# A change to a kernel

A Trainium2 kernel in raw Bass. Each change is traced through the code before it is run; then its result is given, and at the end why.

## The inputs

From the reference program:

~~~python
D_MODEL = 1024
BATCH = 1
SEQ = 128
DEPTH = 1
DEC_BATCH = 1
DEC_SEQ = 512
PAST_LEN = 128
GRID_W = 64
HEAD_DIM = 64
NA_HEADS = D_MODEL // (2 * HEAD_DIM)
DIFF_HEADS = D_MODEL // (4 * HEAD_DIM)
NA_WIDTH = NA_HEADS * HEAD_DIM
DIFF_WIDTH = DIFF_HEADS * 2 * HEAD_DIM
MIX_WIDTH = NA_WIDTH + DIFF_WIDTH
QKV_WIDTH = 3 * NA_WIDTH + 3 * DIFF_WIDTH
NA_WIN_H = 8
NA_WIN_W = 16
N_EXPERTS = 16
EC_CAPACITY_FACTOR = 2
D_FF = int(math.ceil(8 * D_MODEL / 3 / 128)) * 128
ROPE_THETA = 10000.0
Q_BLOCK = 128
NORM_EPS = 1e-5
NEG_INF = -1e30
DEEPNORM_ALPHA = (2.0 * DEPTH) ** 0.25
DEEPNORM_BETA = (8.0 * DEPTH) ** -0.25
kernel_name = "hybrid_na_diffattn_ec_moe_dit_step"
~~~

The reference program's inputs, by name, type and shape:

~~~text
x_prompt: float32 [1, 128, 1024]
x_sample: float32 [1, 512, 1024]
cache_na_k: float32 [1, 1, 8, 128, 64]
cache_na_v: float32 [1, 1, 8, 128, 64]
cache_diff_k: float32 [1, 1, 4, 2, 128, 64]
cache_diff_v: float32 [1, 1, 4, 128, 128]
c: float32 [1, 1024]
c_ctx: float32 [1024]
w_ada: float32 [1, 1024, 6144]
b_ada: float32 [1, 6144]
w_in: float32 [1, 1024, 3072]
w_out: float32 [1, 1024, 1024]
na_rel_bias: float32 [1, 8, 15, 31]
lambda_q1: float32 [1, 64]
lambda_k1: float32 [1, 64]
lambda_q2: float32 [1, 64]
lambda_k2: float32 [1, 64]
subln_g: float32 [1, 128]
ln1_g: float32 [1, 1024]
ln1_b: float32 [1, 1024]
ln2_g: float32 [1, 1024]
ln2_b: float32 [1, 1024]
w_router: float32 [1, 1024, 16]
w_gate: float32 [1, 16, 1024, 2816]
w_up: float32 [1, 16, 1024, 2816]
w_down: float32 [1, 16, 2816, 1024]
~~~

## The kernel

This version passes the check below. Parts that the changes do not touch are left out, as marked.

~~~python
import math
from contextlib import ExitStack
import numpy as np
import concourse.bass as bass
from concourse import mybir
from concourse.alu_op_type import AluOpType as ALU
F32 = mybir.dt.float32
F32R = mybir.dt.float32r
U32 = mybir.dt.uint32
ACT = mybir.ActivationFunctionType
AX_X = mybir.AxisListType.X
P = 128
D = 1024
KT = D // P
HALF_K = KT // 2
CTX = 128
LAT = 512
TOK = CTX + LAT
TT = TOK // P
GRID = 64
ROWS = LAT // GRID
# ... lines 22 to 24 left out
TILE_COLS = P // ROWS
KEY_COLS = 2 * TILE_COLS
NEAR = KEY_COLS * ROWS
NAK = NEAR + CTX
KEY_COL0 = (0, 8, 24, 32)
KINDS = (0, 1, 1, 2)
SHIFTS = (0, -8, -16)
HEADS = 2 * GROUPS
E = 16
CAP_L = 2 * LAT // E
CAP_C = 2 * CTX // E
# ... lines 36 to 42 stand in the diff
CW = 2048
FPC = 2
NC_F = FT // FPC
RING = 6
EARLY = 8
LATE_PER = 4
# ... lines 49 to 52 left out
EPS = 1e-5
# ... lines 54 to 58 left out
        self.sem, self.k = sem, 0
def build(nc, a):
    ctx = ExitStack()
    with ctx:
        def sem(name):
            return ctx.enter_context(nc.semaphore(name))
        ring = ctx.enter_context(nc.sbuf_tensor("ring", [P, RING, CW], F32))
        ps = ctx.enter_context(nc.psum_tensor("ps", [P, 8, 512], F32))
# ... lines 67 to 80 left out
        gA, gB = (take(2 * KT).rearrange("p (k v) -> p k v", k=KT) for _ in range(2))
# ... lines 82 to 89 left out
        UNITS = TT * GROUPS
# ... lines 91 to 97 left out
        V = take((TT + 1) * GROUPS * 256).rearrange("p (t i n) -> p t i n", t=TT + 1, i=GROUPS)
        places.append(ctx.enter_context(ExitStack()))
        xH, xL = (take(KT * TOK, F32R).rearrange("p (k t) -> p k t", k=KT) for _ in range(2))
# ... lines 101 to 117 left out
        v_ready = sem("v_ready")
        dve_own = Tally(sem("dve_own"))
        h_made = sem("h_made")
        wlo_done = sem("wlo_done")
# ... lines 122 to 150 left out
        def chain(ins):
            ins.then_inc(dve_own.sem, 1)
# ... lines 153 to 167 left out
        ada_added = sem("ada_added")
        th_done = sem("th_done")
        x_split = sem("x_split")
        whi_done = sem("whi_done")
        qk_copied = sem("qk_copied")
        v_copied = sem("v_copied")
# ... lines 174 to 185 left out
        with nc.Block() as block:
            @block.sync
            def _(eng):
# ... lines 189 to 200 left out
                for i in range(GROUPS):
# ... lines 202 to 204 left out
                    if i == 0:
                        for j in range(GROUPS):
                            eng.dma_start(kna[:, j, TOK:], a["cacheKT"][j, 0]).then_inc(cache_landed, 16)
                            eng.dma_start(kdf[:, j, TOK:], a["cacheKT"][j, 1]).then_inc(cache_landed, 16)
                            eng.dma_start(V[:, TT, j, :], a["cacheV"][j]).then_inc(cache_landed, 16)
# ... lines 210 to 212 left out
            def _(eng):
                for i in range(GROUPS):
                    eng.wait_ge(v_copied, i * TT + 1)
# ... lines 216 to 222 left out
            def _(eng):
# ... lines 224 to 228 left out
                for n in range(EARLY):
# ... lines 230 to 233 left out
                    if n >= 4:
                        eng.wait_ge(ada_added, n - 3)
                    w = weights(slot("ada", n))
                    for j in range(2):
                        if n == 0 and j == 1:
                            arrived(eng, "ada", 0)
                        for k in range(KT):
                            mm = eng.matmul(ps[:, 4 + n % 4, j * STREAM:(j + 1) * STREAM], w[:, k, j * P:(j + 1) * P],
                                            silu_w[:, k, :], start=(k == 0), stop=(k == KT - 1))
                    mm.then_inc(ada_used, 1)
                def halves(c):
                    return (x.rearrange("p (k n) -> p k n", k=KT) for x in (wHi[:, c % 2, :], wLo))
                def project(i, g):
                    c, n = 3 * i + g // 2, 4 * i + g
                    wh, wl = halves(c)
                    cols = slice((g % 2) * P, (g % 2 + 1) * P)
                    outs = [ps[:, 2 * (n % 2) + b, 0:TOK // 2] for b in range(2)]
                    eng.wait_ge(whi_done, c + 1)
                    if n >= 2:
                        eng.wait_ge(qk_copied, n - 1)
                    for k in range(KT):
                        if n == 0:
                            eng.wait_ge(x_split, k + 1)
                        for out, (t0, t1) in zip(outs, HALVES):
                            eng.matmul(out, wh[:, k, cols], xH[:, k, t0:t1], start=(k == 0), stop=False)
                            eng.matmul(out, wh[:, k, cols], xL[:, k, t0:t1], start=False, stop=False)
                    eng.wait_ge(wlo_done, c + 1)
                    for k in range(KT):
# ... lines 262 to 287 stand in the diff
                        eng.wait_ge(qk_copied, 4 * i + 3 + n)
                        if i:
# ... lines 290 to 296 stand in the diff
                        mm = eng.transpose(ps[:, 6, n * P:(n + 1) * P], src[:, i, 0:CTX], ident)
                    mm.then_inc(kctx_ready, 1)
                    values(i, 3)
                    values(i, 4)
            @block.scalar
            def _(eng):
# ... lines 303 to 309 left out
                def make_high(k):
                    eng.wait_ge(h_made, 2 * k + 2)
                    eng.activation(xH[:, k, :], h32[:, k % 2, :], ACT.Copy).then_inc(th_done, 1)
                def high(c):
# ... lines 314 to 316 left out
                    eng.activation(wHi[:, c % 2, :], ring[:, slot("in", c), :], ACT.Copy).then_inc(whi_done, 1)
                for k in range(0, KT, 2):
                    if k == KT - 2:
                        high(0)
                    eng.wait_ge(ada_added, k + 2)
# ... lines 322 to 330 left out
                def leave(i, g):
# ... lines 332 to 334 left out
                    for b, (t0, t1) in enumerate(HALVES):
                        ins = eng.activation(dst[:, i, t0:t1], ps[:, 2 * (n % 2) + b, 0:TOK // 2], ACT.Copy, scale=sc)
                    ins.then_inc(qk_copied, 1)
                def copy_values(i, t):
                    n = i * TT + t
                    eng.wait_ge(v_ready, n + 1)
                    eng.activation(V[:, t, i, :], ps[:, 4 + n % 2, 0:256], ACT.Copy).then_inc(v_copied, 1)
                eng.wait_ge(crow_landed, 32)
                eng.activation(silu_rows, silu_rows, ACT.Silu).then_inc(silu_spread, 1)
                for i in range(GROUPS):
                    high(3 * i + 1)
                    if i == 1:
                        eng.wait_ge(lam_ready, 2)
                        for m in range(2):
                            ins = eng.activation(lam_s[:, 2 + m:3 + m], lam_s[:, m:m + 1], ACT.Exp)
                        ins.then_inc(lam_exp, 1)
                    leave(i, 0)
                    leave(i, 1)
                    high(3 * i + 2)
                    leave(i, 2)
                    leave(i, 3)
                    if i + 1 < GROUPS:
                        high(3 * i + 3)
# ... lines 358 to 366 left out
            def _(eng):
# ... lines 368 to 371 left out
                chain(eng.tensor_scalar(badaT[:, 1], badaT[:, 1], 1.0, None, ALU.add))
                def early(n):
# ... lines 374 to 376 left out
                    eng.tensor_tensor(modT[:, m, 2 * pair:2 * pair + 2, :], src,
                                      badaT[:, m, 2 * pair:2 * pair + 2].unsqueeze(2).broadcast_to([P, 2, 2]), ALU.add
                                      ).then_inc(ada_added, 1)
                def raw(k):
                    return ring[:, slot("x", k // 2), (k % 2) * TOK:(k % 2 + 1) * TOK]
                def make(k):
# ... lines 383 to 386 left out
                    for v, t0, t1 in ((0, 0, CTX), (1, CTX, TOK)):
                        eng.tensor_scalar(h32[:, 1, t0:t1], raw(k)[:, t0:t1], modT[:, 1, k, v:v + 1],
                                          modT[:, 0, k, v:v + 1], ALU.mult, ALU.add).then_inc(h_made, 1)
                def make_low(k):
                    eng.wait_ge(th_done, k + 1)
                    eng.tensor_tensor(xL[:, k, :], h32[:, k % 2, :], xH[:, k, :].bitcast(F32), ALU.subtract
                                      ).then_inc(x_split, 1)
                def low(c):
                    eng.wait_ge(whi_done, c + 1)
                    if c:
                        eng.wait_ge(*multiplied(c - 1))
                    eng.tensor_tensor(wLo, ring[:, slot("in", c), :], wHi[:, c % 2, :].bitcast(F32), ALU.subtract
                                      ).then_inc(wlo_done, 1)
                def late(j):
                    arrived(eng, "late", j)
                    w = ring[:, slot("late", j), :].rearrange("p (j d) -> p j d", j=2)
                    for jj in range(2):
                        for v in range(2):
                            ins = eng.tensor_tensor_reduce(junk, w[:, jj, :], silu_rows[:, v, :], 1.0, 0.0, ALU.mult, ALU.add,
                                                           flat[:, 2 * (EARLY + j) + jj, v:v + 1])
                            if jj + v < 2:
                                chain(ins)
                    ins.then_inc(late_used, 1)
# ... lines 410 to 422 stand in the diff
                                             ALU.mult, ALU.add, lam_s[:, m:m + 1]).then_inc(lam_ready, 1)
                eng.wait_ge(silu_spread, 1)
                for i in range(GROUPS):
# ... lines 426 to 436 stand in the diff
                        tmp = rtmp[:, n, :]
                        eng.tensor_tensor(tmp, ps[:, 6 + n, :], sinT, ALU.mult).then_inc(rot_read, 1)
                        chain(eng.tensor_tensor(lat, lat, cosT, ALU.mult))
                        eng.wait_ge(rot_read, 2 * i + n + 1)
                        eng.tensor_tensor(lat, lat, tmp, ALU.add).then_inc(rope_done, 1)
                    eng.wait_ge(rope_done, 2 * i + 2)
                eng.wait_ge(late_used, LATE_PER * GROUPS)
                rest = flat[:, 2 * EARLY:, :]
                chain(eng.tensor_tensor(rest, rest, b_flat[:, 2 * EARLY:].unsqueeze(2).broadcast_to([P, 6 * KT - 2 * EARLY, 2]),
                                        ALU.add))
                chain(eng.tensor_scalar(modT[:, 4], modT[:, 4], 1.0, None, ALU.add))
                eng.wait_ge(lam_exp, 1)
                chain(eng.tensor_tensor(lam_s[:, 4:5], lam_s[:, 3:4], lam_s[:, 2:3], ALU.subtract))
                chain(eng.tensor_scalar(lam_s[:, 4:5], lam_s[:, 4:5], -LAMBDA_INIT, None, ALU.add))
# ... lines 451 to 453 left out
        PT = take(11 * P).rearrange("p (c n) -> p c n", c=11)
# ... lines 455 to 460 left out
        aff = take(TT * E).rearrange("p (t e) -> p t e", t=TT)
        amax = take(TT)
        asum = take(TT)
        epsc = take(1)
        lnst = take(TT * 4).rearrange("p (s c) -> p s c", s=TT)
# ... lines 466 to 473 left out
        O = take(2 * D).rearrange("p (b d) -> p b d", b=2)
# ... lines 475 to 477 left out
        h2T = take(D).rearrange("p (k t) -> p k t", k=KT)
# ... lines 479 to 488 left out
        X32 = take(HALF_K * CAP).rearrange("p (k s) -> p k s", k=HALF_K)
        xH, xL = (take(2 * KT * CAP, F32R).rearrange("p (e k s) -> p e k s", e=2, k=KT) for _ in range(2))
# ... lines 491 to 495 left out
        sg_first = sg_flat[:, 0:HALF_K * CAP].rearrange("p (k s) -> p k s", k=HALF_K)
        facc = take(TT * D).rearrange("p (t d) -> p t d", t=TT)
# ... lines 498 to 502 left out
        lnS = take(4 * TT).rearrange("p (c t) -> p c t", c=4)
# ... lines 504 to 519 left out
        t_ready = sem("t_ready")
        t_copied = sem("t_copied")
        o_ready = sem("o_ready")
        o_done = sem("o_done")
        rms_sq = sem("rms_sq")
        rms_rt = sem("rms_rt")
# ... lines 526 to 531 stand in the diff
        shares_read = sem("shares_read")
        fold_done = sem("fold_done")
        ln_scaled = sem("ln_scaled")
        var_ready = sem("var_ready")
        std_ready = sem("std_ready")
# ... lines 537 to 548 left out
        ORDER = (0, 1, 2, 3, 4)
        O_BANK, WIDE_BANK = 6, 7
        PARTS = ((0, 0, NAK), (1, NAK, 2 * NAK), (2, 2 * NAK, 2 * NAK + TOK), (3, 2 * NAK + TOK, 2 * NAK + 2 * TOK))
        STEPS = UNITS + 1
        END = TT - 1
        R_COL, A_COL = 2 * P, 3 * P
        FIRST_PART, LAST_PART = (0, 1, 2, 4, 5, 6), (3, 7)
        def unit(u):
            return ORDER[u // GROUPS], u % GROUPS
# ... lines 558 to 584 left out
        turn_no = {}
        for k in range(STEPS):
            if 1 <= k <= UNITS:
                for n in range(len(turns(unit(k - 1)[0]))):
                    turn_no["p", k - 1, n] = len(turn_no)
# ... lines 590 to 593 left out
        for use in (("o", END, 0), ("o", END, 1), ("o", END, 2), ("x", END - 1, 0), ("x", END - 1, 1), ("x", END, 0), ("x", END, 1)):
# ... lines 595 to 599 left out
        def high(eng, n):
            arrived(eng, "exp", n)
            eng.activation(wH[:, n % SPLITS, :], ring[:, slot("exp", n), :], ACT.Copy).then_inc(wh_done, 1)
        def low(eng, n):
            eng.wait_ge(wh_done, n + 1)
            eng.tensor_tensor(wL[:, n % SPLITS, :], ring[:, slot("exp", n), :], wH[:, n % SPLITS, :].bitcast(F32),
                              ALU.subtract).then_inc(chunk_used, 1)
# ... lines 607 to 615 left out
        with nc.Block() as block:
            @block.sync
            def _(eng):
# ... lines 619 to 624 left out
                def load_x(s):
                    if s >= 3:
                        eng.wait_ge(acc_stored[s % 3], 16 * (s // 3))
                    eng.dma_start(x1[:, s % 3, :], a["x"][ORDER[s]]).then_inc(x_landed[s % 3], 16)
# ... lines 629 to 653 left out
            def _(eng):
# ... lines 655 to 666 left out
                def keep_rows(s):
                    eng.wait_ge(norm_done, s + 1)
                    eng.dma_start(token_rows(x1_rows, ORDER[s]), x1[:, s % 3, :]).then_inc(x1_stored, 16)
                def start_sum(s):
                    x = x1[:, s % 3, :]
                    eng.wait_ge(x1_stored, 16 * (s + 1))
                    eng.wait_ge(t_ready, turn_no["x", s, 1] + 1)
                    eng.wait_ge(ln_scaled, 2)
                    eng.tensor_tensor(x, x, lnG, ALU.mult).then_inc(x1_gained, 1)
                    eng.wait_ge(x1_gained, s + 1)
                    eng.tensor_tensor(x, x, lnB, ALU.add).then_inc(x1_scaled, 1)
                    eng.wait_ge(x1_scaled, s + 1)
                    eng.dma_start(token_rows(acc_rows, ORDER[s]), x).then_inc(acc_stored[s % 3], 16)
                for k in range(STEPS):
                    if GROUPS + 2 <= k + 1 < UNITS:
                        finish_tab(k + 1)
                    if k == GROUPS:
                        eng.wait_ge(ln_landed, 32)
                        eng.tensor_scalar(lnG, lnG, ALPHA, None, ALU.mult).then_inc(ln_scaled, 1)
                        eng.tensor_scalar(lnB, lnB, ALPHA, None, ALU.mult).then_inc(ln_scaled, 1)
                    if due("route", k) is not None:
                        start_sum(due("route", k))
                    if due("turn x", k) is not None:
                        keep_rows(due("turn x", k))
# ... lines 691 to 696 stand in the diff
                eng.wait_ge(x1_stored, 16 * TT)
                eng.wait_ge(rows_stored, 16)
                eng.wait_ge(rows_known, 1)
                fetch(eng, 0)
                for b, n in enumerate((2, 2, 1)):
                    eng.wait_ge(acc_stored[b], 16 * n)
            @block.tensor
            def _(eng):
                def scores(u):
# ... lines 706 to 708 left out
                    own = slice(t * P, (t + 1) * P)
                    keys = slice(TOK, TOK + CTX) if t else slice(0, CTX)
                    sides = (slice(0, 64), slice(64, 128))
                    if t:
                        k0 = CTX + ROWS * KEY_COL0[t - 1]
                        for m, h in enumerate(sides):
                            eng.matmul(ps[:, 2 * m, 0:NEAR], qna[h, i, own], kna[h, i, k0:k0 + NEAR], start=True, stop=True)
                    for m, h in enumerate(sides):
                        eng.matmul(ps[:, 2 * m, NEAR:NAK], qna[h, i, own], kna[h, i, keys], start=True, stop=True)
                    for m, h in enumerate(sides):
                        mm = eng.matmul(ps[:, 2 * m, NAK:NAK + CTX], qdf[h, i, own], kdf[h, i, keys], start=True, stop=True)
                    mm.then_inc(s_ready, 1)
                    if t:
                        for m, h in enumerate(sides):
                            mm = eng.matmul(ps[:, 2 * m + 1, :], qdf[h, i, own], kdf[h, i, CTX:TOK], start=True, stop=True)
                        mm.then_inc(s_ready, 1)
                def turn_bank(use):
                    n = turn_no[use]
                    if n >= 2:
                        eng.wait_ge(t_copied, n - 1)
                    return 4 + n % 2
                def turn_p(u, n):
# ... lines 731 to 739 left out
                    for c in range(cs):
                        mm = eng.transpose(ps[:, bank, c * P:(c + 1) * P], src[:, (first + c) * P:(first + c + 1) * P], ident)
                    mm.then_inc(t_ready, 1)
                def turn_tile(name, s, half, src):
                    bank = turn_bank((name, s, half))
                    for c in range(4):
                        k = half * 4 + c
                        mm = eng.transpose(ps[:, bank, c * P:(c + 1) * P], src[:, k * P:(k + 1) * P], ident)
                    mm.then_inc(t_ready, 1)
                def near_values(t, i, c, m):
# ... lines 750 to 752 left out
                    if c == 2:
                        return V[:, TT, i, n]
# ... lines 755 to 757 left out
                def weigh_near(u, m):
                    t, i = unit(u)
                    eng.wait_ge(t_copied, turn_no["p", u, m] + 1)
# ... lines 761 to 768 left out
                def weigh_all(u):
                    t, i = unit(u)
                    eng.wait_ge(t_copied, turn_no["p", u, len(turns(t)) - 1] + 1)
                    cs = 5 if t else 1
                    for c in range(cs):
                        v = V[:, (c if c else TT) if t else 0, i, P:2 * P]
                        mm = eng.matmul(ps[:, O_BANK, P:2 * P], PT[:, 6 + c, :], v, start=(c == 0), stop=(c == cs - 1))
                    mm.then_inc(o_ready, 1)
                def project(s, half, js, bank=WIDE_BANK):
                    first, last = js[0] == 0, js[-1] == KT - 1
                    if first and s < END:
                        eng.wait_ge(t_copied, turn_no["o", s, 1] + 1)
# ... lines 781 to 784 left out
                    if s == END:
                        eng.wait_ge(t_copied, turn_no["o", s, 1 if first else 2] + 1)
                    for j in js:
                        c = 2 * half + j // HALF_K
                        if s == 0 and j % HALF_K == 0:
                            arrived(eng, "out", c)
                        w = ring[:, slot("out", c), (j % HALF_K) * 512:(j % HALF_K + 1) * 512]
                        mm = eng.matmul(ps[:, bank, :], turned(s)[:, j, :], w, start=(j == 0), stop=(j == KT - 1))
                        if s == END and j in LAST_PART:
                            mm.then_inc(out_used, 1)
                    if s < END and last:
                        mm.then_inc(half_ready, 1)
                def turn_norm(s):
                    eng.wait_ge(norm_done, s + 1)
                    for half in range(2):
                        turn_tile("x", s, half, x1[:, s % 3, :])
                def route(s, bank=O_BANK):
                    if s >= END - 1:
                        eng.wait_ge(logits_read, s)
# ... lines 804 to 809 stand in the diff
                def turn_shares(s, bank=O_BANK):
                    eng.wait_ge(aff_done, s + 1)
                    if s >= END - 1:
                        eng.wait_ge(shares_read, s)
                    eng.transpose(ps[0:E, bank, A_COL:A_COL + P], aff[:, ORDER[s], :], ident).then_inc(aff_turned, 1)
                eng.wait_ge(cache_landed, 48 * GROUPS)
                for k in range(STEPS):
# ... lines 817 to 835 left out
                    if due("half 1, first", k) is not None:
                        project(due("half 1, first", k), 1, range(HALF_K))
                    if due("half 1, rest", k) is not None:
                        project(due("half 1, rest", k), 1, range(HALF_K, KT))
                    if due("half 0, first", k) is not None:
                        project(due("half 0, first", k), 0, range(HALF_K))
                    if due("half 0, rest", k) is not None:
                        project(due("half 0, rest", k), 0, range(HALF_K, KT))
# ... lines 844 to 850 left out
                project(END - 1, 1, range(HALF_K))
# ... lines 852 to 854 left out
                for part in range(2):
                    bank = turn_bank(("o", END, part))
                    for c in range(3):
                        j = HALF_K * part + c
                        mm = eng.transpose(ps[:, bank, c * P:(c + 1) * P], O[:, END % 2, j * P:(j + 1) * P], ident)
                    mm.then_inc(t_ready, 1)
                project(END - 1, 1, range(HALF_K, KT))
# ... lines 862 to 865 left out
                for c, j in enumerate(LAST_PART):
                    mm = eng.transpose(ps[:, bank, c * P:(c + 1) * P], O[:, END % 2, j * P:(j + 1) * P], ident)
                mm.then_inc(t_ready, 1)
# ... lines 869 to 882 left out
            def _(eng):
# ... lines 884 to 889 left out
                def copy_p(u, n):
# ... lines 891 to 894 left out
                    use = turn_no["p", u, n]
                    eng.wait_ge(t_ready, use + 1)
                    eng.activation(PT[:, c0:c0 + cs, :].rearrange("p c n -> p (c n)"), ps[:, 4 + use % 2, 0:cs * P],
                                   ACT.Copy).then_inc(t_copied, 1)
                def root(s, part=0):
                    hs = heads_of(s, part)
                    n = slice(4 * s + hs[0], 4 * s + hs[-1] + 1)
                    eng.wait_ge(rms_sq, s + part + 1)
                    eng.activation(rms[:, 1, n], rms[:, 0, n], ACT.Sqrt).then_inc(rms_rt, 1)
# ... lines 904 to 910 stand in the diff
                    v = min(ORDER[s], 1)
# ... lines 912 to 918 stand in the diff
                        ins.then_inc(t_copied, 1)
                def raise_logits(s):
                    t = ORDER[s]
                    eng.wait_ge(logits_read, s + 1)
                    eng.activation(aff[:, t, :], aff[:, t, :], ACT.Exp, accum_out=asum[:, t:t + 1]).then_inc(aff_exp, 1)
                for k in range(STEPS):
# ... lines 925 to 942 left out
                    if due("turn x", k) is not None:
                        modulate(due("turn x", k))
                    s = due("turn o", k)
                    if s is not None:
                        if s:
                            eng.wait_ge(half_ready, 2 * s)
                        for half in range(2):
                            use = turn_no["o", s, half]
                            eng.wait_ge(t_ready, use + 1)
                            eng.activation(OT[:, 4 * half:4 * half + 4, :].rearrange("p k t -> p (k t)"),
                                           ps[:, 4 + use % 2, :], ACT.Copy).then_inc(t_copied, 1)
# ... lines 954 to 958 left out
                for part in range(2):
                    use = turn_no["o", END, part]
                    eng.wait_ge(t_ready, use + 1)
                    eng.activation(turned(END)[:, HALF_K * part:HALF_K * part + 3, :].rearrange("p k t -> p (k t)"),
                                   ps[:, 4 + use % 2, 0:3 * P], ACT.Copy).then_inc(t_copied, 1)
                spread(END - 1)
                use = turn_no["o", END, 2]
                eng.wait_ge(t_ready, use + 1)
                eng.activation(turned(END)[:, 3:KT:4, :], ps[:, 4 + use % 2, 0:2 * P].rearrange("p (c t) -> p c t", c=2),
                               ACT.Copy).then_inc(t_copied, 1)
# ... lines 969 to 975 stand in the diff
            @block.vector
            def _(eng):
                def maxima(u):
                    t, i = unit(u)
                    waits = u + max(u - GROUPS, 0) + 1
                    eng.wait_ge(s_ready, waits)
                    for m in range(2):
                        src, out = columns(m, t), stat[:, u, m:m + 1]
                        if t:
                            eng.wait_ge(tab_done, u - GROUPS + 1)
                            eng.tensor_tensor_reduce(src, src, tabs[:, u % 3, m, :], 1.0, 3e38, ALU.add, ALU.min,
# ... lines 987 to 994 left out
                def combine(u):
# ... lines 996 to 998 left out
                    chain(eng.tensor_scalar(rec[:, u, 3:4], rec[:, u, 3:4], total[:, u, 2:3], lam_s[:, 4:5], ALU.mult, ALU.mult))
                    eng.scalar_tensor_tensor(out=probs(u, 2, t), in0=probs(u, 3, t), scalar=rec[:, u, 3:4],
                                             in1=probs(u, 2, t), op0=ALU.mult, op1=ALU.add).then_inc(a_done, 1)
                def outputs(u):
                    t, i = unit(u)
                    s = u // GROUPS
                    if s >= 2 and i == 0:
                        eng.wait_ge(t_ready, turn_no["o", s - 2, 1] + 1)
                    eng.wait_ge(o_ready, u + 1)
                    src = ps[:, O_BANK, :]
                    for m in range(2):
                        c0 = i * P + m * HD
                        eng.tensor_scalar(O[:, s % 2, c0:c0 + HD], src[:, m * HD:(m + 1) * HD], rec[:, u, m:m + 1], None,
                                          ALU.mult)
                    eng.tensor_scalar(O[:, s % 2, LAT + i * P:LAT + (i + 1) * P], src[:, P:2 * P], rec[:, u, 2:3], None,
                                      ALU.mult).then_inc(o_done, 1)
                def heads(s, h):
                    return O[:, s % 2, LAT + h * P:LAT + (h + 1) * P]
                def squares(s, part=0):
                    hs = heads_of(s, part)
                    eng.wait_ge(o_done, GROUPS * s + hs[-1] + 1)
                    for h in hs:
                        ins = eng.tensor_tensor_reduce(scr[:, 0:P], heads(s, h), heads(s, h), 1.0 / P, EPS, ALU.mult, ALU.add,
                                                       rms[:, 0, 4 * s + h:4 * s + h + 1])
                        if h < hs[-1]:
                            chain(ins)
                    ins.then_inc(rms_sq, 1)
                def scale_heads(s, part=0):
# ... lines 1027 to 1030 left out
                    for h in hs:
                        ins = eng.scalar_tensor_tensor(out=heads(s, h), in0=heads(s, h),
                                                       scalar=rms[:, 2, 4 * s + h:4 * s + h + 1], in1=subg,
                                                       op0=ALU.mult, op1=ALU.mult)
                    ins.then_inc(o_scaled, 1)
                def gated(s, half):
# ... lines 1037 to 1047 left out
                    eng.tensor_tensor(scr, ps[:, bank, :], G1[:, cols], ALU.mult).then_inc(wide_read, 1)
                    eng.wait_ge(x_landed[s % 3], 16 * (s // 3 + 1))
                    eng.wait_ge(wide_read, 2 * s + half + 1)
                    chain(eng.scalar_tensor_tensor(out=x, in0=x, scalar=ALPHA, in1=scr, op0=ALU.mult, op1=ALU.add))
                def half_moments(s, c):
                    chain(eng.bn_stats(bnst[:, c, :], x1[:, s % 3, c * 512:(c + 1) * 512]))
                def moments(s):
                    eng.bn_aggr(lnst[:, s, 0:2], bnst).then_inc(var_ready, 1)
                    eng.wait_ge(var_ready, s + 1)
                def normalise(s):
                    x = x1[:, s % 3, :]
# ... lines 1059 to 1064 stand in the diff
                    logits = ps[:, O_BANK if s < END - 2 else 1, R_COL:R_COL + E]
                    chain(eng.tensor_reduce(amax[:, t:t + 1], logits, AX_X, ALU.max))
                    eng.tensor_scalar(aff[:, t, :], logits, amax[:, t:t + 1], None, ALU.subtract).then_inc(logits_read, 1)
                def share(s):
                    t = ORDER[s]
                    eng.wait_ge(aff_exp, s + 1)
                    chain(eng.reciprocal(asum[:, t:t + 1], asum[:, t:t + 1]))
                    eng.tensor_scalar(aff[:, t, :], aff[:, t, :], asum[:, t:t + 1], None, ALU.mult).then_inc(aff_done, 1)
                def keep_shares(s):
                    t = ORDER[s]
                    eng.wait_ge(aff_turned, s + 1)
                    src = ps[0:E, O_BANK if s < END - 2 else 3, A_COL:A_COL + P]
                    if t == 0:
                        ins = eng.tensor_copy(affT[0:E, 0:CTX], src)
                    else:
                        dst = affH[(t - 1) // 2].rearrange("p (r w) -> p r w", w=GRID // 2)
                        c0 = (t - 1) % 2 * TILE_COLS
                        ins = eng.tensor_copy(dst[:, :, c0:c0 + TILE_COLS], src.rearrange("p (w r) -> p r w", r=ROWS))
                    ins.then_inc(shares_read, 1)
                    eng.wait_ge(shares_read, s + 1)
# ... lines 1085 to 1089 left out
                def merge():
# ... lines 1091 to 1094 left out
                    chain(eng.tensor_tensor(tie[0:E], tie[0:E], pref[0:E], ALU.mult))
                    chain(eng.tensor_tensor(pref[0:E], valA, valB, ALU.is_ge))
                    chain(eng.tensor_tensor(pref[0:E], pref[0:E], tie[0:E], ALU.subtract))
                    chain(eng.tensor_scalar(tie[0:E], spot[0:E, CAP:CAP + CAP_L][:, ::-1], float(CTX + LAT // 2), None, ALU.add))
                    chain(eng.tensor_tensor(spotF[0:E, 0:CAP_L], spotF[0:E, 0:CAP_L], tie[0:E], ALU.subtract))
                    chain(eng.tensor_tensor(spotF[0:E, 0:CAP_L], spotF[0:E, 0:CAP_L], pref[0:E], ALU.mult))
                    chain(eng.tensor_tensor(spotF[0:E, 0:CAP_L], spotF[0:E, 0:CAP_L], tie[0:E], ALU.add))
                    eng.tensor_tensor(valA, valA, valB, ALU.max).then_inc(spot_done, 1)
                for k in range(STEPS):
# ... lines 1104 to 1114 left out
                    if k == 0:
# ... lines 1116 to 1118 left out
                        chain(eng.tensor_scalar(subg, subg, 1.0 - LAMBDA_INIT, None, ALU.mult))
# ... lines 1120 to 1122 left out
                    if k == 3:
                        for v in range(2):
                            chain(eng.tensor_tensor(gA[:, :, v], modT[:, 4, :, v], ln1c[:, 0], ALU.mult))
                            chain(eng.tensor_tensor(gB[:, :, v], modT[:, 4, :, v], ln1c[:, 1], ALU.mult))
                            ins = eng.tensor_tensor(gB[:, :, v], gB[:, :, v], modT[:, 3, :, v], ALU.add)
                            if v == 0:
                                chain(ins)
                        ins.then_inc(fold_done, 1)
# ... lines 1131 to 1169 left out
                half_moments(END, 0)
                first_half(range(2, 5))
                shift_logits(END - 1)
                gated(END, 1)
                half_moments(END, 1)
# ... lines 1175 to 1180 stand in the diff
                keep_shares(END - 1)
                shift_logits(END)
                share(END)
                keep_shares(END)
                for r in range(CAP_L // 8):
                    pick(affH[1], CAP + 8 * r, last=r == CAP_L // 8 - 1)
# ... lines 1187 to 1218 left out
        f_landed = [sem(f"f_landed{t}") for t in range(TT)]
# ... lines 1220 to 1222 left out
        TURN_BANKS = (3, 6)
# ... lines 1224 to 1227 left out
        yH, yL = (x.rearrange("p e k s -> p (e k s)")[0:CAP, 0:D] for x in (xH, xL))
# ... lines 1229 to 1243 left out
        with nc.Block() as block:
            @block.sync
            def _(eng):
# ... lines 1247 to 1262 left out
                eng.wait_ge(stored, 16 * 2 * TT)
            @block.gpsimd
            def _(eng):
                fetch(eng, 1)
                for e in range(E - 1):
# ... lines 1268 to 1270 left out
                    eng.tensor_tensor(y, y, g2_rows[0:CAP], ALU.mult).then_inc(y_scaled, 1)
# ... lines 1272 to 1274 left out
                    eng.indirect_dma_start(acc_rows, bass.IndirectOffsetOnAxis(idxT[0:CAP, e:e + 1], 0), y, None,
                                           compute_op=ALU.add).then_inc(y_added, 16)
# ... lines 1277 to 1281 left out
            def _(eng):
                def turn_x(e, half):
# ... lines 1284 to 1286 left out
                    for k in range(HALF_K):
                        kk = half * HALF_K + k
                        mm = eng.transpose(x_turn(e, half, k), Xg[0:CAP, e % 2, kk * P:(kk + 1) * P],
                                           ident[0:CAP, 0:CAP])
                    mm.then_inc(x_turned, 1)
                def turn_h(Q):
# ... lines 1293 to 1295 left out
                    for f in range(FPC):
                        mm = eng.transpose(ps[:, TURN_BANKS[Q % 2], f * P:f * P + CAP],
                                           hid[0:CAP, Q % 2, f * P:(f + 1) * P], ident[0:CAP, 0:CAP])
                    mm.then_inc(ht_ready, 1)
                turn_x(0, 0)
                turn_x(0, 1)
                for e, p, n in each_piece():
                    b = n % SPLITS
                    if p < LAST:
                        q, half = p // 2, p % 2
                        Q = e * NC_F + q
# ... lines 1307 to 1318 left out
                        for k in range(HALF_K):
                            kk = half * HALF_K + k
                            mm = eng.matmul(out, xH[:, e % 2, kk, :], wL[:, b, k * 512:(k + 1) * 512],
                                            start=False, stop=(kk == KT - 1))
                    else:
# ... lines 1324 to 1335 left out
                        for f in range(FPC):
                            for d in range(2):
                                mm = eng.matmul(ps[0:CAP, 4 + d, :], hH[:, c * FPC + f, :],
                                                wL[:, b, f * D + d * 512:f * D + (d + 1) * 512],
                                                start=False, stop=(c == NC_F - 1 and f == FPC - 1))
                    mm.then_inc(piece_used, 1)
# ... lines 1342 to 1345 left out
                for t in range(TT):
# ... lines 1347 to 1359 left out
                    for d in range(2):
                        if t == 0:
                            eng.wait_ge(ylow_done, d + 1)
                        mm = eng.matmul(ps[:, b + d, :], place, yL[:, d * 512:(d + 1) * 512], start=False, stop=True)
                    mm.then_inc(f_summed, 1)
            @block.scalar
            def _(eng):
                def split_x(H):
# ... lines 1368 to 1373 left out
                    eng.wait_ge(x_moved, 2 * HALF_K * (H + 1))
# ... lines 1375 to 1384 left out
                for e, p, n in each_piece():
# ... lines 1386 to 1389 left out
                    if p % 2 == 1 and 5 <= p <= LAST + 3:
                        q = (p - 5) // 2
                        Q = e * NC_F + q
# ... lines 1393 to 1397 left out
                    if p % 2 == 0 and 8 <= p <= LAST + 6:
                        q = (p - 8) // 2
                        Q = e * NC_F + q
# ... lines 1401 to 1426 left out
            def _(eng):
# ... lines 1428 to 1434 left out
                def scale_x(H):
                    eng.wait_ge(x_turned, H + 1)
                    for out, src, scale, bias in scaled(H, range(2, HALF_K)):
                        eng.tensor_scalar(out, src, scale, bias, ALU.mult, ALU.add).then_inc(x_moved, 1)
# ... lines 1439 to 1442 left out
                for e, p, n in each_piece():
                    if n >= READY:
                        low(eng, n)
                    if p % 2 == 1 and 5 <= p <= LAST + 3:
                        Q = e * NC_F + (p - 5) // 2
# ... lines 1448 to 1450 left out
                        eng.tensor_tensor(hid[0:CAP, Q % 2, :], sg[0:CAP, Q % 2, :],
                                          ps[0:CAP, UP_BANKS[Q % 3], 256:512], ALU.mult).then_inc(h_ready, 1)
                    if p % 2 == 0 and 8 <= p <= LAST + 6:
                        q = (p - 8) // 2
                        Q = e * NC_F + q
# ... lines 1456 to 1470 left out
                for d in range(2):
                    cols = slice(d * 512, (d + 1) * 512)
                    eng.scalar_tensor_tensor(out=Ysb[0:CAP, 1, cols], in0=ps[0:CAP, 4 + d, :], scalar=gT[0:CAP, E - 1:E],
                                             in1=g2_rows[0:CAP, cols], op0=ALU.mult, op1=ALU.mult).then_inc(ylast_done, 1)
# ... lines 1475 to 1479 left out
                for t in range(TT):
# ... lines 1481 to 1486 left out
                    for d in range(2):
                        cols = slice(d * 512, (d + 1) * 512)
                        eng.scalar_tensor_tensor(out=f[:, cols], in0=n_out[:, cols], scalar=lnS[:, 3, t:t + 1], in1=ln2B[:, cols],
                                                 op0=ALU.mult, op1=ALU.add).then_inc(y_done, 1)
# ... lines 1491 to 1510 left out
    half = HD // 2
# ... lines 1512 to 1592 left out
~~~

## The check

Each version is built for the chip and then run in the instruction-level simulator with its race detector on. The run must end, and the outputs must be finite and agree with the reference within bounds. A version can fail by a data race, a semaphore race, a deadlock, NaN or inf, wrong values, a read of memory that it has not written, or a refusal by the build. The simulator fills memory that was never written with NaN and refuses most reads of bytes that still belong to an earlier tile.

## Change 1, to the kernel above

~~~diff
--- before.py
+++ after.py
@@ -36,7 +36,7 @@
 CAP = CAP_L + CAP_C
 STREAM = 96
 SPLITS = 4
-READY = 2
+READY = 1
 WARM = 8
 FF = 2816
 FT = FF // P
@@ -262,26 +262,30 @@
                         for out, (t0, t1) in zip(outs, HALVES):
                             mm = eng.matmul(out, wl[:, k, cols], xH[:, k, t0:t1], start=False, stop=(k == KT - 1))
                     mm.then_inc(qk_ready, 1)
-                def values(i, t):
+                def values(i, t, high=True, low=True):
                     c, n = 3 * i + 2, i * TT + t
                     wh, wl = halves(c)
                     out, own = ps[:, 4 + n % 2, 0:256], slice(t * P, (t + 1) * P)
-                    eng.wait_ge(whi_done, c + 1)
-                    if n >= 2:
-                        eng.wait_ge(v_copied, n - 1)
-                    else:
-                        eng.wait_ge(ada_added, EARLY)
-                    for k in range(KT):
-                        eng.matmul(out, xH[:, k, own], wh[:, k, :], start=(k == 0), stop=False)
-                        eng.matmul(out, xL[:, k, own], wh[:, k, :], start=False, stop=False)
-                    eng.wait_ge(wlo_done, c + 1)
-                    for k in range(KT):
-                        mm = eng.matmul(out, xH[:, k, own], wl[:, k, :], start=False, stop=(k == KT - 1))
-                    mm.then_inc(v_ready, 1)
+                    if high:
+                        eng.wait_ge(whi_done, c + 1)
+                        if n >= 2:
+                            eng.wait_ge(v_copied, n - 1)
+                        else:
+                            eng.wait_ge(ada_added, EARLY)
+                        for k in range(KT):
+                            eng.matmul(out, xH[:, k, own], wh[:, k, :], start=(k == 0), stop=False)
+                            eng.matmul(out, xL[:, k, own], wh[:, k, :], start=False, stop=False)
+                    if low:
+                        eng.wait_ge(wlo_done, c + 1)
+                        for k in range(KT):
+                            mm = eng.matmul(out, xH[:, k, own], wl[:, k, :], start=False, stop=(k == KT - 1))
+                        mm.then_inc(v_ready, 1)
                 for i in range(GROUPS):
                     for g in range(4):
                         project(i, g)
-                    values(i, 0)
+                    values(i, 0, low=False)
+                    values(i, 1, low=False)
+                    values(i, 0, high=False)
                     if i == 0:
                         eng.wait_ge(const_landed, 16 * (n_const - 1))
                     for n, src in enumerate((qdf, kdf)):
@@ -290,7 +294,7 @@
                             eng.wait_ge(kctx_copied, i)
                             eng.wait_ge(rope_done, 2 * i)
                         eng.matmul(ps[:, 6 + n, :], rotM, src[:, i, CTX:TOK], start=True, stop=True).then_inc(rot_ready, 1)
-                    values(i, 1)
+                    values(i, 1, high=False)
                     values(i, 2)
                     eng.wait_ge(rot_read, 2 * i + 1)
                     for n, src in enumerate((kna, kdf)):
@@ -410,13 +414,14 @@
                     eng.wait_ge(late_used, j + 1)
                 for k in range(0, KT, 2):
                     early(k)
+                    if k == KT - 2:
+                        low(0)
                     early(k + 1)
                     eng.wait_ge(ada_added, k + 2)
                     eng.wait_ge(h_made, 2 * k + 2)
                     make(k + 1)
                     make_low(k)
                     make_low(k + 1)
-                low(0)
                 eng.wait_ge(crow_landed, 32)
                 for m in range(2):
                     eng.tensor_tensor_reduce(lam_tmp[:, m, :], lam_in[:, 2 * m, :], lam_in[:, 2 * m + 1, :], 1.0, 0.0,
@@ -426,11 +431,17 @@
                     if i:
                         low(3 * i)
                     late(LATE_PER * i)
+                    if i == 0:
+                        low(1)
                     late(LATE_PER * i + 1)
-                    low(3 * i + 1)
+                    if i:
+                        low(3 * i + 1)
                     late(LATE_PER * i + 2)
+                    if i == 0:
+                        low(2)
                     late(LATE_PER * i + 3)
-                    low(3 * i + 2)
+                    if i:
+                        low(3 * i + 2)
                     for n, x in enumerate((qdf, kdf)):
                         eng.wait_ge(rot_ready, 2 * i + n + 1)
                         lat = x[:, i, CTX:TOK]
@@ -526,6 +537,7 @@
         o_scaled = sem("o_scaled")
         half_ready = sem("half_ready")
         logit_ready = sem("logit_ready")
+        rest_modulated = sem("rest_modulated")
         aff_turned = sem("aff_turned")
         wide_read = sem("wide_read")
         logits_read = sem("logits_read")
@@ -691,6 +703,8 @@
                 start_sum(END - 2)
                 for s in (END - 1, END):
                     keep_rows(s)
+                    if s == END:
+                        eng.wait_ge(shares_read, TT)
                     start_sum(s)
                 for n in range(READY):
                     low(eng, n)
@@ -804,6 +818,8 @@
                     for j in range(KT):
                         if j % HALF_K == 0:
                             eng.wait_ge(t_copied, turn_no["x", s, j // HALF_K] + 1)
+                            if s == END:
+                                eng.wait_ge(rest_modulated, j // HALF_K + 1)
                         mm = eng.matmul(ps[:, bank, R_COL:R_COL + E], h2T[:, j, :], wroute[:, j, :],
                                         start=(j == 0), stop=(j == KT - 1))
                     mm.then_inc(logit_ready, 1)
@@ -904,7 +920,7 @@
                 def spread(s):
                     eng.wait_ge(var_ready, s + 1)
                     eng.activation(lnst[:, s, 2:3], lnst[:, s, 1:2], ACT.Sqrt, bias=epsc).then_inc(std_ready, 1)
-                def modulate(s):
+                def modulate(s, mine=4):
                     if s >= 1:
                         eng.wait_ge(logit_ready, s)
                     eng.wait_ge(fold_done, 1)
@@ -912,7 +928,7 @@
                     for half in range(2):
                         use = turn_no["x", s, half]
                         eng.wait_ge(t_ready, use + 1)
-                        for c in range(4):
+                        for c in range(mine):
                             j = 4 * half + c
                             ins = eng.activation(h2T[:, j, :], ps[:, 4 + use % 2, c * P:(c + 1) * P], ACT.Identity,
                                                  bias=gB[:, j, v:v + 1], scale=gA[:, j, v:v + 1])
@@ -969,7 +985,7 @@
                 modulate(END - 1)
                 raise_logits(END - 1)
                 spread(END)
-                modulate(END)
+                modulate(END, mine=2)
                 raise_logits(END)
                 for n in range(READY):
                     high(eng, n)
@@ -1059,6 +1075,17 @@
                     eng.wait_ge(std_ready, s + 1)
                     chain(eng.reciprocal(lnst[:, s, 3:4], lnst[:, s, 2:3]))
                     eng.tensor_scalar(x, x, lnst[:, s, 0:1], lnst[:, s, 3:4], ALU.subtract, ALU.mult).then_inc(norm_done, 1)
+                def share_modulation(s):
+                    eng.wait_ge(logit_ready, s)
+                    v = min(ORDER[s], 1)
+                    for half in range(2):
+                        use = turn_no["x", s, half]
+                        eng.wait_ge(t_ready, use + 1)
+                        for c in range(2, 4):
+                            j = 4 * half + c
+                            ins = eng.tensor_scalar(h2T[:, j, :], ps[:, 4 + use % 2, c * P:(c + 1) * P], gA[:, j, v:v + 1],
+                                                    gB[:, j, v:v + 1], ALU.mult, ALU.add)
+                        ins.then_inc(rest_modulated, 1)
                 def shift_logits(s):
                     t = ORDER[s]
                     eng.wait_ge(logit_ready, s + 1)
@@ -1175,6 +1202,7 @@
                 moments(END)
                 normalise(END)
                 share(END - 1)
+                share_modulation(END)
                 first_half(range(5, CAP_L // 8))
                 chain(eng.tensor_scalar(rowA[0:E], spot[0:E, 0:CAP_L], 5, None, ALU.logical_shift_right))
                 chain(eng.tensor_scalar(spotF[0:E, 0:CAP_L], spot[0:E, 0:CAP_L], float(CTX), None, ALU.add))
~~~

### Trace

**Step 1. The hunks, in order.**
- `READY` goes 2 → 1. It bounds the `low` loop on gpsimd, the `high` loop on scalar and the `n >= READY` test in `each_piece`.
- `values(i, t)` splits into high and low halves. The order becomes high(0), high(1), low(0), rotation, low(1). It touches banks 4/5, `v_copied`, `v_ready`, `whi_done` and `wlo_done`.
- Vector's `low(0)` moves between `early(6)` and `early(7)`.
- For i = 0, `low(1)` and `low(2)` each move one `late` earlier.
- `rest_modulated` is a new semaphore.
- Gpsimd waits `shares_read >= TT` before `start_sum(END)`.
- `route(END)` also waits on `rest_modulated`.
- Scalar's `modulate(END)` does c = 0, 1. Vector's `share_modulation(END)` does c = 2, 3 from the same turn banks into `h2T`.

**Step 2. `values`, PSUM.** For i = 0, n = 0 uses bank 4 and n = 1 uses bank 5. High(0) opens bank 4 with `start=(k == 0)` and high(1) opens bank 5. Low(0) then adds to bank 4 and low(1) to bank 5. Would the second start clear the first group's bits? The Trainium skill's PSUM page limits that clear to the bank holding the output, so bank 4 keeps its bits. Rotation writes 6 and 7 in between. Both sums are whole at their `v_ready` increments, which still come in the order n = 0, 1.

**Step 3. `values`, waits.** At i = 1, n = 5 waits `v_copied >= 4` and n = 6 waits `v_copied >= 5`, now ahead of low(5). The fifth increment is the copy of n = 4, whose `v_ready` was posted by the full `values(0, 4)`. At i = 3, n = 15 and 16 wait for 14 and 15, both from the group before. No wait needs a product of its own group. The scalar calls of `copy_values` are left out; the project step of group 1 needs `leave(1, 0)`, and a normal per-group copy loop precedes it. For n = 0 and 1, `ada_added >= 8` covers vector's reads of banks 4 and 5.

**Step 4. `wHi` and `wLo` lifetimes.** Low(1) reads `wl` of c = 3i+2 after rotation. Can vector's `low(3i+3)` overwrite it? It waits `multiplied(c - 1)`, whose body is left out. The tensor work on c = 3i+2 ends at `values(i, 4)` exactly as before, and the total of `v_ready` is unchanged, so that guard keeps its meaning.

**Step 5. `low(0)` earlier.** It waits `whi_done >= 1`. Scalar posts that from `high(0)` at k = 6, before its `ada_added >= 8` wait. To get there scalar must finish k = 4, which needs `ada_added >= 6` and halves that vector finished in its own k = 4 trip. Could the load of "in" 0 depend on `early(7)` or `make(7)`? In the old order `make(7)` comes after `wait_ge(h_made, 14)`, and scalar contributes to that only after `high(0)`, so such a dependence on `make(7)` would already have hung. `early(7)` posts `ada_added` 8; tensor's ada 7 asks only for 4, and its slot is given back by `ada_used`. There is no cycle here.

**Step 6. `low(1)` and `low(2)` earlier.**
- `low(1)` needs `whi_done >= 2` and the end of project(0, 1). Tensor needs `wlo_done >= 1` and `x_split` 8 for that, both posted before; scalar reaches `high(1)` after `silu_spread`.
- `low(2)` needs `high(2)`, behind leave(0, 0) and leave(0, 1), and projects (0, 2), (0, 3), which need `wlo_done >= 2` and `qk_copied` 1, 2. All are available.

Ring: one group holds three "in" and four "late" chunks, seven items, with six slots. A load of "in" 1 would have to stand six or more places behind late 1 to need its release, or "in" 2 behind late 3. The loading order is left out; an interleaved order leaves ample distance.

**Step 7. `share_modulation(4)`, sources and destination.** `h2T` still held tile s = 3's values for `route(3)`. `eng.wait_ge(logit_ready, s)` waits for 4, the end of `route(3)`. The sources wait `t_ready` for ("x", 4, half). Are `gA` and `gB` visible to vector, which never waits on `fold_done`? `logit_ready` 4 implies `t_copied` by scalar's `modulate`, which waited `fold_done >= 1`. So the last `gB` write is ordered. The two [P, 1] scalars are both F32, and F32 PSUM to SBUF is legal for vector.

Columns: scalar writes j = 0, 1, 4, 5 and vector j = 2, 3, 6, 7. That is all eight, with v = 1 and the same affine formula.

**Step 8. `route(4)`.** At j = 0 it waits the scalar copy and `rest_modulated >= 1`, at j = 4 the next copy and 2. Vector increments once per half, after its second op in queue order. The Trainium skill describes VectorE as a strict FIFO, and the first op's output precedes the second's completion. So each count covers both columns.

**Step 9. Two readers of one turn bank.** Both engines are released by the same `t_ready`. Scalar reads columns 0:256 and vector 256:512 of one bank, same partitions, with nothing between them. The PSUM page says a ScalarE read with a VectorE read on one bank × quadrant collides on silicon. This is a real hazard there. Does the check count it? No bytes are written, so it is no data race by bytes. The unchanged expert block has a related shape: vector's `scale_x` takes `range(2, HALF_K)` after `x_turned`, and `x_moved` counts 8 per half, so the other four come from elsewhere, apparently scalar. With `UP_BANKS` using three banks, `TURN_BANKS` 3 and 6 and outputs 4 and 5, few banks remain for `x_turn`; its definition is left out. That is evidence, not a closing line, and the question stays partly open.

**Step 10. Reuse of the turn banks.** `turn_bank` guards only with `t_copied`, which does not cover vector's reads. Uses ("x", 4, 0) and ("x", 4, 1) are the last two in the printed list and take different banks. No later turn in this block reuses them, and later tensor work follows `route(4)`, which waited `rest_modulated`.

**Step 11. Deadlock in the tail.** Vector runs `normalise(4)`, `share(3)`, `share_modulation(4)`, then picks and `keep_shares(3)`. Tensor's turn of x(4) needs `norm_done` 5, already issued. If `turn_shares(3)` stands before it, that needs `aff_done` 4 from `share(3)` and `shares_read` 3, both earlier. `route(4)` needs `logits_read` 4 from `shift_logits(3)`, also earlier. Gpsimd's wait for `shares_read` 5 leads through `aff_turned`, `aff_done`, `aff_exp`, `logits_read` and `logit_ready`; none passes through `start_sum(4)`. Gpsimd's later work follows it, and the wait is therefore met.

**Step 12. `READY = 1`.** Chunk 0 is made by scalar and gpsimd in the middle block; from n = 1 vector's `low(eng, n)` takes over, once each. `chunk_used` gets its first increment from gpsimd before the block ends and all later ones from vector, so the handover is ordered as before. Scalar's matching test lies in the left-out lines 1386 to 1389.

**Step 13. Weighing.** The orderings, counts and column splits all hold on the printed lines. The riskiest new access is vector's read of the turn bank beside scalar's; `eng.wait_ge(t_ready, use + 1)` orders it after the write, and only the read-read bank sharing remains as a possible B. The unseen ring order and `each_piece` guards are smaller doubts. The forecast is a pass.

Verdict before the run: it passes the check (chance of passing: 76 in 100).

### Result

The version failed with a data race.

~~~text
PsumBankConflict: PSUM bank conflict (core 0): Activation READ(ps) and the earlier DVE READ(ps) both use PSUM bank 5, partitions 0-31, and nothing orders them: the earlier instruction is DVE instruction #594 and engine Activation is only synchronized with DVE instructions through #592.
Prior Instruction I-4591 : DVE TensorScalarPtr out=[dt.float32@place62_set+384:[[1024, 128], [1, 128]]] in=[dt.float32@ps_set+2944:[[4096, 128], [1, 128]], dt.float32@place7_set+7:[[16, 128], [1, 1]], dt.float32@place8_set+7:[[16, 128], [1, 1]]] op0=AluOpType.mult reverse0=False op1=AluOpType.add reverse1=False apply_transpose=False is_tensor_scalar_addr=False is_scalar_tensor_tensor=False is_tensor_tensor_scan=False negate_second_output=False  update:S[rest_modulated]++1
Current Instruction I-3889 : ACT Activation wait:S[t_ready]>=96 out=[dt.float32@place62_set:[[1024, 128], [1, 128]]] in=[dt.float32@ps_set+2560:[[4096, 128], [1, 128]], dt.float32@place8_set+1:[[16, 128], [1, 1]], dt.float32@place7_set+1:[[16, 128], [1, 1]], 0] func=ActivationFunctionType.Identity 
~~~

## Trying a fix

Step 9 found this: offsets 2560 (Activation, j = 0) and 2944 (DVE, c = 3) lie in bank 5, and `t_ready` 96 releases both readers. A repair can order the reads per bank; waiting on `t_copied` in `share_modulation` still lets the engines overlap on opposite halves.

~~~diff
--- before.py
+++ after.py
@@ -1081,5 +1081,5 @@
                     for half in range(2):
                         use = turn_no["x", s, half]
-                        eng.wait_ge(t_ready, use + 1)
+                        eng.wait_ge(t_copied, use + 1)
                         for c in range(2, 4):
                             j = 4 * half + c
~~~

`t_copied` at `use + 1` follows both scalar reads of that half, and scalar waited on `t_ready`, so the transposes stay ordered too. Scalar's next half lies in the other bank. No cycle shows: `modulate(END)` needs only `share_modulation`'s predecessors on vector, and `route(END)` already waits on both counts. The remaining risk is the expert block under `READY = 1`, which the failed run may not have reached; its ring order and scalar guard are left out. Chance of passing: 86 in 100.

The patched version passed the check.

The run confirms the cure in the simulator, not on a chip: the two engines' reads of each half's bank are now ordered. Within a half the engines take turns, but scalar's second half may still run beside vector's first. In `route(END)` the wait on `t_copied` is now redundant, since `rest_modulated` follows it. No run tested `READY = 1` or the other hunks alone. The try's "No cycle shows" also rests on left-out lines: the tensor calls of `turn_norm(END)` and `route(END)` are not printed, so it is the run that shows there is no deadlock.

## Why change 1 failed

The PSUM page's rule goes by bank and quadrant, reads against reads included. Before the change only scalar's `modulate(END)` read these banks after the turn in the middle block.

The hazard is real on a chip where the two reads overlap in time: with overlapping streams, the Trainium skill's PSUM page measured a ScalarE read beside a VectorE read on one bank and quadrant, disjoint columns too, as `PSUM_COLLISION` on 20 of 20 executes, mostly with wrong data.

The trace in hindsight. Step 9 went wrong. It had the exact pair, "Scalar reads columns 0:256 and vector 256:512 of one bank", and the page's rule, then wrote "No bytes are written, so it is no data race by bytes". That assumed a checker that goes by bytes, which nothing in the description of the check says; the result counts a PSUM bank conflict as a data race.

It then leaned on `scale_x` with `range(2, HALF_K)` as evidence of tolerance. The printed lines show neither the bank of `x_turn` nor the scalar side's reads of it, so that shape proves nothing.

Step 13 called this the riskiest access and left the bank sharing as a mere possibility, yet forecast a pass. Its "The orderings, counts and column splits all hold on the printed lines" is false of the orderings: the `t_ready` wait that it cites orders each read after tensor's write only, not one reader against the other.

Step 3's "No wait needs a product of its own group" is true only of the waits that moved: the unchanged `values(i, 2)` waits for `v_copied` at 5i + 1, the copy of its own group's first tile. The failure does not turn on it.

Steps 7, 8 and 10 hold, and the patched version still rests on them.

To carry over. When a change lets two of TensorE, ScalarE and VectorE access PSUM without an order between them, reads included, check that their accesses lie in different banks or quadrants, or add a semaphore that orders them. Disjoint columns and a common wait on the producer are not enough.
